# A change to a kernel

A Trainium2 kernel in Tile. Each change is traced through the code before it is run; then its result is given, and at the end why.

## The inputs

From the reference program:

~~~python
D_MODEL = 1024
BATCH = 1
SEQ = 256
DEPTH = 2
CHUNK = 64
EPS = 1e-6
ROPE_BASE = 10000.0
RET_HEADS = 4
RET_DIM = 128
RET_VDIM = 128
ATT_HEADS = 8
ATT_DIM = 64
ATT_LEFT_CHUNKS = 8
REL_CLIP = 128
REL_SIZE = CHUNK - 1 + REL_CLIP + 1
SB_HEADS = 16
SB_DIM = 64
SB_BLOCK = 128
N_EXPERTS = 16
N_GROUPS = 4
TOP_K = 2
D_EXPERT = 512
N_EVEN = (DEPTH + 1) // 2
N_ODD = DEPTH // 2
RET_W = RET_HEADS * RET_DIM
RET_VW = RET_HEADS * RET_VDIM
ATT_W = ATT_HEADS * ATT_DIM
EVEN_IN = 2 * RET_W + 2 * RET_VW + 3 * ATT_W
EVEN_MIX = RET_VW + ATT_W
EVEN_SPLITS = (RET_W, 2 * RET_W, 2 * RET_W + RET_VW, 2 * RET_W + 2 * RET_VW,
               2 * RET_W + 2 * RET_VW + ATT_W, 2 * RET_W + 2 * RET_VW + 2 * ATT_W)
SB_W = SB_HEADS * SB_DIM
ODD_IN = 3 * SB_W
HEAD_DIM = 64
N_A_LAYERS = DEPTH // 2
N_B_LAYERS = DEPTH - N_A_LAYERS
MEM_LEN = 256
MEM_HEADS = 4
MEM_W = MEM_HEADS * HEAD_DIM
RWKV_HEADS = (D_MODEL - MEM_W) // HEAD_DIM
RWKV_W = RWKV_HEADS * HEAD_DIM
BLOCK = 128
def setup_inputs(seed=0):
    out = dict(first_inputs(seed))
    for name, value in second_inputs(seed + 1).items():
        if name != "x":
            out[name + "_2"] = value
    return out
def setup_inputs(seed=0):
    import zlib
    import numpy as np
    out = dict(_drawn_inputs(seed))
    spreads = {}
    factors = {'att_q_norm_g': 8.0,
     'att_k_norm_g': 3.64,
     'ffn_pre_norm_2': 4.765,
     'mix_norm_2': 3.517,
     'ffn_post_norm_2': 5.769,
     'mem_norm_2': 8.0,
     'mem_q_norm_2': 8.0,
     'mem_k_norm_2': 8.0,
     'a_w_up_2': 5.368,
     'a_a0_2': 3.176,
     'a_kk_scale_2': 64.0,
     'a_k_a_2': 6.016,
     'a_lnx_g_2': 52.633,
     'a_lnx_b_2': 64.0,
     'b_q_norm_2': 8.0,
     'kv_norm_2': 22.355,
     'kv_k_norm_2': 21.697,
     'rel_bias_2': 17.36}
    for name, (base, spread) in spreads.items():
        noise = np.random.default_rng([zlib.crc32(name.encode()), seed]).standard_normal(out[name].shape)
        drawn = base * np.exp(spread * noise) if base else spread * noise
        out[name] = __import__('jax').numpy.asarray(drawn.astype(out[name].dtype))
    for name, factor in factors.items():
        out[name] = (out[name] * factor).astype(out[name].dtype)
    return out
~~~

## The kernel

This version passes the check below. Parts that the changes do not touch are left out, as marked.

~~~python
import itertools
import math
from contextlib import ExitStack, nullcontext
from types import SimpleNamespace
import numpy as np
import concourse.bass as bass
import concourse.tile as tile
from concourse import mybir
F32 = mybir.dt.float32
BF16 = mybir.dt.bfloat16
I32 = mybir.dt.int32
AF = mybir.ActivationFunctionType
OP = mybir.AluOpType
AX = mybir.AxisListType
NEG = -1e30
EPS = 1e-6
VEC = {}
def _vec_layout():
    n = 0
    for name, w in [
        ("c", 8), ("ada_b0", 48), ("ada_b1", 48), ("n1_0", 8), ("n1_1", 8), ("n2_0", 8), ("n2_1", 8),
        ("attq", 1), ("attk", 1), ("rb", 16), ("rw", 128),
        ("fpre0", 8), ("fpre1", 8), ("mix0", 8), ("mix1", 8), ("fpost0", 8), ("fpost1", 8),
        ("memn0", 8), ("memn1", 8), ("memq0", 1), ("memq1", 1), ("memk0", 1), ("memk1", 1),
        ("mu", 20), ("w0", 6), ("a0", 6), ("kks", 6), ("ka", 6), ("rk", 6), ("lnxg", 6), ("lnxb", 6),
        ("bq", 1), ("kvn", 8), ("kvk", 1),
    ]:
        VEC[name] = (n, w)
        n += w
    return n
NVEC = _vec_layout()
def _cols(v):
    return np.asarray(v).reshape(-1, 128).T
def _lay_a(w, cb=256):
    k, n = w.shape
    return w.reshape(k // 128, 128, n // cb, cb).transpose(2, 1, 0, 3).reshape(n // cb, 128, -1)
def _lay_b(w):
    k, n = w.shape
    return w.reshape(2, k // 256, 128, n // 512, 512).transpose(3, 0, 2, 1, 4).reshape(n // 256, 128, -1)
def _lay_d(w):
    k, n = w.shape
    b = w.reshape(k // 128, 128, n // 128, 128).transpose(2, 0, 1, 3).reshape(-1, 16, 128, 128)
    return b.transpose(0, 2, 1, 3).reshape(b.shape[0], 128, -1)
def _lay_k(w):
    return w.reshape(-1, 2, 128, 1024).transpose(0, 2, 1, 3).reshape(-1, 128, 2048)
def _pick(w, starts, n):
    return np.concatenate([w[:, s:s + n] for s in starts], 1)
def _consts():
    p = np.arange(128)[:, None]
    f = np.arange(128)[None, :]
    cm = np.stack([np.asarray(x, np.float32) for x in (p == f, -1.0 * (p >= f), f > p)], 1)
    t, s = p % 64, np.arange(64)[None, :]
    lv = [((t // (2 * n)) == (s // (2 * n))) & ((t // n) % 2 == 1) & ((s // n) % 2 == 0) for n in (1, 2, 4, 8, 16, 32)]
    l1t = ((t // 2) == (s // 2)) & (t % 2 == 0) & (s % 2 == 1)
    rm = [x.astype(np.float32) for x in lv[:1] + [x | (t == s) for x in lv[1:]] + [l1t, t < s]]
    t2 = np.concatenate([t < s, t <= s], 1)
    same = (p // 64) == (f // 64)
    rm += [t == s, t2, same, (p == f) - same / 64.0, (p // 64) == np.arange(2)[None, :]]
    rm = np.concatenate([np.asarray(x, np.float32) for x in rm], 1)
    inv = np.float32(10000.0) ** (-np.arange(0, 128, 2, dtype=np.float32) / np.float32(128))
    ang = np.arange(256, dtype=np.float32)[None, :] * inv[:, None]
    cos, sin = np.cos(ang), np.sin(ang)
    rope = np.stack([np.concatenate([cos, cos]), np.concatenate([sin, -sin])], 1).astype(np.float32)
    h = np.arange(4, dtype=np.float64)
    lg = np.log(1.0 - 2.0 ** (-5.0 - h))
    j = np.arange(128)[:, None, None]
    i = np.arange(256)[None, None, :]
    dec = np.exp(lg[None, :, None] * np.abs(i - j)) * ((j // 64) <= (i // 64)) * 128 ** -0.5
    return {
        "cm": cm.reshape(128, -1),
        "rm": np.concatenate([rm, np.zeros((128, 1024 - rm.shape[1]), np.float32)], 1),
        "rope": rope.reshape(128, -1),
        "dec": dec.astype(np.float32).reshape(128, -1),
    }
def _t5_buckets():
    d = np.arange(0, 256, dtype=np.int64)
    out = {}
    for dil in (1, 4, 16):
        dist = (d // dil) * dil
        df = np.maximum(dist, 1).astype(np.float32)
        large = 16 + (np.log(df / np.float32(16)) / np.float32(math.log(128.0)) * np.float32(16)).astype(np.int32)
        out[dil] = np.where(dist < 16, dist, np.minimum(large, 31))
    return out
def lay_out(inp):
    a = {k: np.asarray(v) for k, v in inp.items()}
    o = {}
    o["xT"] = a["x"][0].T.reshape(8, 128, 256).transpose(1, 0, 2).reshape(128, 2048)
    o["memT"] = a["mem_2"][0].T.reshape(8, 128, 256).transpose(1, 0, 2).reshape(128, 2048)
    vec = np.zeros((128, NVEC), np.float32)
    def put(name, v):
        s, w = VEC[name]
        vec[:, s:s + w] = v
    def two(v):
        return np.concatenate([v, v]).reshape(128, 1)
    put("c", _cols(a["c"][0]))
    for l in range(2):
        put(f"ada_b{l}", _cols(a["ada_b"][l]))
        put(f"n1_{l}", _cols(a["norm1_g"][l]))
        put(f"n2_{l}", _cols(a["norm2_g"][l]))
        put(f"fpre{l}", _cols(a["ffn_pre_norm_2"][l]))
        put(f"mix{l}", _cols(a["mix_norm_2"][l]))
        put(f"fpost{l}", _cols(a["ffn_post_norm_2"][l]))
        put(f"memn{l}", _cols(a["mem_norm_2"][l]))
        put(f"memq{l}", two(a["mem_q_norm_2"][l]))
        put(f"memk{l}", two(a["mem_k_norm_2"][l]))
    put("attq", two(a["att_q_norm_g"][0]))
    put("attk", two(a["att_k_norm_g"][0]))
    put("rb", np.broadcast_to(a["router_b"], (128, 16)))
    put("rw", a["router_w"].reshape(8, 128, 16).transpose(1, 0, 2).reshape(128, 128))
    order = [2304, 2432] + [768 * j + 128 * p for p in range(6) for j in range(3)]
    put("mu", _cols(_pick(a["a_shift_mu_2"], order, 128)))
    for n, k in [("w0", "a_w0_2"), ("a0", "a_a0_2"), ("kks", "a_kk_scale_2"), ("ka", "a_k_a_2"), ("lnxg", "a_lnx_g_2"), ("lnxb", "a_lnx_b_2")]:
        put(n, _cols(a[k][0]))
    put("rk", _cols(a["a_r_k_2"][0].reshape(-1)))
    put("bq", two(a["b_q_norm_2"][0]))
    put("kvn", _cols(a["kv_norm_2"]))
    put("kvk", two(a["kv_k_norm_2"]))
    o["vec"] = vec
    p = np.arange(128)[:, None]
    m = np.arange(256)[None, :]
    dist = 128 + p - m
    o["cbias"] = a["att_rel_bias"][0][:, np.clip(dist, -63, 128) + 63].transpose(1, 0, 2).reshape(128, -1)
    tb = np.full((128, 12, 256), NEG, np.float32)
    bk = _t5_buckets()
    for g, dil in enumerate((1, 4, 16)):
        ok = (dist >= 0) & (dist % dil == 0)
        if dil == 1:
            ok &= dist <= 128
        b = a["rel_bias_2"][bk[dil][np.clip(dist, 0, 255)]]
        for h in range(4):
            tb[:, 4 * g + h] = np.where(ok, b[:, :, 4 * g + h], np.float32(NEG))
    o["dbias"] = tb.reshape(128, -1)
    for l in range(2):
        w = a["ada_w"][l]
        o[f"ada{l}"] = w.reshape(8, 128, 3, 2048).transpose(2, 0, 1, 3).reshape(24, 128, 2048)
        o[f"eg{l}"] = np.concatenate([_lay_b(w) for w in a["exp_w_gate"][l]])
        o[f"eu{l}"] = np.concatenate([_lay_b(w) for w in a["exp_w_up"][l]])
        o[f"ed{l}"] = np.concatenate([_lay_a(w, 512) for w in a["exp_w_down"][l]])
        for s in ("pre", "post"):
            w = a[f"ffn_{s}_w_in_2"][l]
            gu = np.stack([w[:, :2816].reshape(1024, 22, 128), w[:, 2816:].reshape(1024, 22, 128)], 2)
            o[f"f{s}i{l}"] = _lay_a(gu.reshape(1024, 5632))
            o[f"f{s}o{l}"] = _lay_d(a[f"ffn_{s}_w_out_2"][l])
        o[f"memkv{l}"] = _lay_a(a["mem_w_kv_2"][l])
    w = a["even_w_in"][0]
    o["even_i"] = _lay_a(_pick(w, [256 * i for i in (0, 1, 2, 3, 4, 5, 6, 7, 8, 10, 12, 9, 11, 13)], 256))
# ... lines 147 to 164 left out
RWKV_LANES = 3
RWKV_BANKS = dict(pp=1, g0=(1, 1), g1=(1, 1), l0=2, l1=2, l2=2)
RWKV_ORDER = "M s0 s1 s2 p0 s3 m0 p1 s4 s5 p2 m1 s6 m2 s7 s8 p3 p4 s9 a3 a0 m3 m4 a1 p5 m5"
B_ORDER = "n M0 q2 M1 q1 q0 P1 P0"
B_OUT = 1, 0
B_BANKS = dict(pp=2, tn=1, a0=2, a1=2, x=1)
SHARED_ORDER = "012345"
LO_SHARED, LO_B = "VP", "PPP"
SHARED_BANKS = dict(pp=6, kp=(0, 6), x=2)
EVEN_ORDER = "g0 a g1 a a h0 a a h1 a"
ODD_ORDER = "3100"
ADA0 = ((0, 1, 0, 4), (0, 1, 4, 8), (0, 2, 0, 4), (0, 2, 4, 8), (1, 0, 0, 4), (1, 0, 4, 8))
ADA1 = ((1, 1, 0, 4), (1, 1, 4, 8), (1, 2, 0, 4), (1, 2, 4, 8))
LO_FIRST = ("V", "V")
LO_RWKV = "VP"
LO_FFN = "V"
ADA_ROOMS = "wa1 wa0 r r r w1 w2 w3"
ROOMS0, ROOMS1 = "wa0 wa1", "wa0 wa1"
MOE_ROOMS = "xl xh wa0 wa1 A B r C r D r mh ml"
OUT0, OUT1 = (2, 3, 0, 1), (2, 3, 0, 1)
LO_MOE = "PV"
AHEAD = 3
OVER = 4
LATE = (4, 4)
EVEN_BANKS = dict(pp=2, tn=1, ad=1, a0=2, a1=2)
ODD_BANKS = dict(pp=2, o=1, ad=1, z0=2, z1=2)
MOE_BANKS = dict(acc=4, g=2, x=2)
UNITS = {"A": 27, "B": 21, "C": 9, "P": 8}
C64 = slice(0, 64), slice(64, 128)
class Pair(tuple):
    def __new__(cls, both):
        p = super().__new__(cls, (both[:, 0], both[:, 1]))
        p.both = both
        return p
class Net:
    def __init__(self, ctx, tc, a):
        self.tc, self.nc, self.a = tc, tc.nc, a
        self.pool = ctx.enter_context(tc.tile_pool(name="sb", bufs=1))
        self.psum = ctx.enter_context(tc.tile_pool(name="ps", bufs=1, space=bass.MemoryType.PSUM))
        self.n = self.nlo = 0
        self.map, self.turn, self.ahead = {}, {}, {}
        self.lo_engines = [None, None]
        self.wtags, self.wturn, self.once = ["w0", "w1", "w2", "w3"], 0, []
    def tile(self, shape, tag, dt=F32, bufs=1):
        self.n += 1
        return self.pool.tile(list(shape), dt, tag=tag, bufs=bufs, name=f"{tag}_{self.n}")
    def use(self, **units):
        self.map = {}
        for cls, spec in units.items():
            at = 0
            for name, k in spec.items():
                if isinstance(k, tuple):
                    at, k = k
                self.map[name] = [f"{cls}{at + i}" for i in range(k)]
                at += k
                assert at <= UNITS[cls], (cls, name)
    def t(self, name, shape, dt=F32, bufs=2):
        if name not in self.map:
            return self.tile(shape, "s_" + name, dt, bufs)
        u = self.map[name]
        self.turn[name] = i = self.turn.get(name, -1) + 1
        return self.tile(shape, u[i % len(u)], dt)
    def ps(self, name, shape=(128, 512)):
        u = self.map[name]
        self.turn[name] = i = self.turn.get(name, -1) + 1
        self.n += 1
        return self.psum.tile(list(shape), F32, tag=u[i % len(u)], name=f"p{self.n}")
    def wload(self, src, tag=None):
# ... lines 233 to 237 left out
        if tag in self.map:
            parts = [self.t(tag, [128, 512]) for _ in range(4)]
            for i, p in enumerate(parts):
                self.nc.sync.dma_start(p, src[:, 512 * i:512 * i + 512])
            return parts.__getitem__
        if tag == "r":
            parts = [self.tile([128, 1024], n, bufs=3) for n in ("wh", "wl")]
            for i, p in enumerate(parts):
                self.nc.sync.dma_start(p, src[:, 1024 * i:1024 * i + 1024])
            return lambda k: parts[k // 2][:, k % 2 * 512:k % 2 * 512 + 512]
        t = self.tile([128, 2048], tag)
        self.nc.sync.dma_start(t, src)
        return lambda k: t[:, 512 * k:512 * k + 512]
    def raw(self, name, i):
        t = self.tile([128, 2048], self.wtags[self.wturn % len(self.wtags)])
        self.wturn += 1
        self.nc.sync.dma_start(t, self.a[name][i])
        return t
    def ws(self, name, i):
# ... lines 257 to 262 left out
        for h in range(2):
            hi, lo = (self.tile([128, 1024], n, F32R, 3) for n in ("wh", "wl"))
# ... lines 265 to 268 left out
    def v(self, name):
        s, w = VEC[name]
        return self.vec[:, s:s + w]
    def mm(self, out, lhsT, rhs, start, stop, **k):
        return self.nc.tensor.matmul(out, lhsT, rhs, start=start, stop=stop, skip_group_check=True, **k)
    def mm3(self, out, a, b, start, stop):
        self.mm(out, a[0], b[0], start, False)
        self.mm(out, a[0], b[1], False, False)
        self.mm(out, a[1], b[0], False, stop)
    def mm2(self, out, a, x, start, stop):
        self.mm(out[:, 0], a[1], x[0], start, False)
        self.mm(out, a[0], x.both, False, stop)
    def tr(self, out, x):
        p = x.shape[0]
        self.nc.tensor.transpose(out, x, self.ident[:p, :p])
    def split(self, src, hi, lo, eng=None):
        self.nc.scalar.activation(hi, src, AF.Copy)
        (eng or self.nc.vector).tensor_tensor(lo, src, hi.bitcast(F32), op=OP.subtract)
    def rsqrt(self, v, n, lane="", out=None):
        V = self.nc.vector
# ... lines 289 to 301 left out
    def prep(self, bank, gain=None, x=None, late=1):
        st = []
        def get():
            if not st:
                st.append(SimpleNamespace(gain=gain, x=None, n=0, late=late, ms=self.ps(bank, [128, 2]) if bank else None))
                if gain is not None:
                    st[0].x = x() if x else self.xtiles()
            return st[0]
        return get
    def xtiles(self):
        t = [self.tile([128, 4, 2, 256], n, F32R) for n in ("xh", "xl")]
        return [Pair(t[k // 4][:, k % 4]) for k in range(8)]
    def step(self, st, d, src=None):
        nc = self.nc
        st = st()
        src = self.xT[:, d] if src is None else src
        if st.ms is not None:
            sq = self.tile([128, 256], "sq" if st.n else "acc", bufs=3 if st.n else 1)
            nc.scalar.activation(sq, src, AF.Square)
            n, st.n = st.n, st.n + 1
            if n == 0:
                st.acc = sq
            elif n < 8 - st.late:
                nc.gpsimd.tensor_tensor(st.acc, st.acc, sq, op=OP.add)
            if n >= 7 - st.late:
                for t in range(2):
                    st.last = self.mm(st.ms[:, t:t + 1], (st.acc if n == 7 - st.late else sq)[:, t * 128:t * 128 + 128], self.ones1,
                                      n == 7 - st.late and t == 0, n == 7)
        if st.gain is not None:
            hi, lo = st.x[d]
            nc.scalar.activation(hi, src, AF.Copy, scale=st.gain[:, d:d + 1])
            nc.vector.scalar_tensor_tensor(lo, src, st.gain[:, d:d + 1], hi.bitcast(F32), op0=OP.mult, op1=OP.subtract)
    def fin(self, st, bank, wide=True):
        if hasattr(st, "rB"):
# ... lines 336 to 345 left out
        st.rB = self.tile([128, 256], "rB", bufs=2)
        nc.scalar.activation(st.rB, p.rearrange("p t z -> p (t z)"), AF.Copy)
    def modulated(self, st, gain, shift):
        nc = self.nc
        x = self.xtiles()
        for k in range(8):
            hi, lo = x[k]
            t = self.t("nx", [128, 256])
            nc.vector.tensor_tensor(t, self.xT[:, k], st.rB, op=OP.mult)
            nc.vector.tensor_scalar(t, t, gain[:, k:k + 1], shift[:, k:k + 1], op0=OP.mult, op1=OP.add)
            self.split(t, hi, lo)
        return x
    def proj_T(self, name, i, x, bank="pp"):
        w = self.ws(name, i)
        p = self.ps(bank, [128, 2, 256])
        for h in range(2):
            for b in range(2):
                for k in range(4):
                    c = k * 256 + b * 128
                    self.mm3(p[:, b], [y[:, c:c + 128] for y in w[h]], x[4 * h + k], h == b == k == 0, h == 1 and k == 3)
        return p
    def proj_Y(self, name, i, x, bank="pp"):
        w = self.ws(name, i)
        p = self.ps(bank, [128, 2, 256])
        for h in range(2):
            for t in range(2):
                for k in range(4):
                    self.mm3(p[:, t], [y[:, t * 128:t * 128 + 128] for y in x[4 * h + k]],
                             [y[:, k * 256:k * 256 + 256] for y in w[h]], h == t == k == 0, h == 1 and k == 3)
        return p
    def residual(self, name, mix, chunks, banks, after, gate=None):
# ... lines 377 to 392 left out
    def proj_steps(self, name, i, x, bank="pp"):
        w = self.ws(name, i)
        p = self.ps(bank, [128, 2, 256])
        for h in range(2):
            for b in range(2):
                for k in range(4):
                    c = k * 256 + b * 128
                    self.mm3(p[:, b], [y[:, c:c + 128] for y in w[h]], x[4 * h + k], h == b == k == 0, h == 1 and k == 3)
                    if k % 2:
                        yield
        return p
    def partial(self, name, mix, c, bank):
        w = self.ws(name, c)
        for d in range(0, 8, 2):
            p = self.ps(bank, [128, 2, 256])
            for h in range(2):
                for i in range(2):
                    e = 128 * (d + i)
                    self.mm3(p[:, i], [y[:, e:e + 128] for y in w[h]], mix[2 * c + h], h == i == 0, h == 1)
                yield
            self.nc.vector.tensor_tensor(self.xT[:, d:d + 2], p, self.xT[:, d:d + 2], op=OP.add)
    def head_norm(self, ps, r=None, bufs=None):
        V = self.nc.vector
# ... lines 416 to 435 left out
    def turned(self, x, bank):
        p = self.ps(bank, [128, 2, 256])
        for t in range(2):
            for i in range(2):
                self.tr(p[:, i, t * 128:t * 128 + 128], x[:, t, i * 128:i * 128 + 128])
        return p
    def channels(self, x, gain, dst, bank="tn"):
        self.nc.scalar.activation(dst, self.turned(x, bank), AF.Copy, scale=gain)
    def attend(self, groups, bias, causal, hi, lo, lanes, room=None):
        nc = self.nc
        V = nc.vector
        G = len(groups)
        for t in range(2):
            L = lanes[t % len(lanes)]
            J = 1 if causal and t == 0 else 2
# ... lines 451 to 453 left out
            else:
                P = self.t("P" + L, [128, 2, G, kw])
                Ps = [P[:, h] for h in range(2)]
            src = list(Ps)
            first = 0
            for n, b in bias:
# ... lines 460 to 464 left out
                for h, p in enumerate(ps):
                    if b is None:
                        src[h] = p
                    else:
                        V.tensor_tensor(Ps[h][:, first:first + n], p, b(h)[:, :, 256 - kw:], op=OP.add)
# ... lines 470 to 472 left out
            for h in range(2):
                V.tensor_reduce(m[:, h:h + 1], src[h].rearrange("p g k -> p (g k)"), axis=AX.X, op=OP.max, negate=True)
                nc.scalar.activation(Ps[h], src[h], AF.Exp, bias=m[:, h:h + 1], accum_out=sm[:, h:h + 1])
            V.reciprocal(rs, sm)
            blocks = [(h, g, j) for h in range(2) for g in range(G) for j in range(J)]
            PT = {}
            for b0 in range(0, len(blocks), 4):
# ... lines 480 to 483 left out
                T = self.t("PT" + L, [128, 4, 128])
# ... lines 485 to 497 left out
    def setup(self):
        nc = self.nc
        V = nc.vector
        self.vec = self.tile([128, NVEC], "vec")
        nc.sync.dma_start(self.vec, self.a["vec"])
        self.cm = self.tile([128, 3, 128], "cm")
        nc.sync.dma_start(self.cm, self.a["cm"].rearrange("p (m f) -> p m f", f=128))
        self.ident, self.negsuf, self.later = (self.cm[:, i] for i in range(3))
        self.ones1 = self.tile([128, 1], "ones1")
        V.memset(self.ones1, 1.0)
        self.xT = self.tile([128, 8, 256], "xT")
        self.pcol = self.tile([128, 12], "pcol")
        nc.gpsimd.iota(self.pcol, pattern=[[128, 12]], base=0, channel_multiplier=1, allow_small_or_imprecise_dtypes=True)
        self.e64 = self.tile([128, 16], "e64")
        nc.gpsimd.iota(self.e64, pattern=[[64, 16]], base=0, channel_multiplier=0, allow_small_or_imprecise_dtypes=True)
        self.down16 = self.tile([128, 16], "down16")
        nc.gpsimd.iota(self.down16, pattern=[[-1, 16]], base=16, channel_multiplier=0, allow_small_or_imprecise_dtypes=True)
    def load(self, t, src):
        self.nc.sync.dma_start(t, src)
        return t
    def mixed(self):
        t = [self.tile([128, 4, 2, 256], n, F32R) for n in ("mh", "ml")]
        return [Pair(t[k // 4][:, k % 4]) for k in range(8)]
    def ada(self, l, r, k0, k1, tags):
        nc = self.nc
        if k0 == 0:
            if r == 0:
                self.mod[l] = self.tile([128, 48], f"mod{l}")
# ... lines 526 to 533 left out
        t = self.tile([128, 512], "BX")
# ... lines 535 to 541 left out
    def silu_c(self):
        nc = self.nc
        th = self.tile([128, 8], "cth")
        nc.scalar.activation(th, self.v("c"), AF.Tanh, scale=0.5)
        nc.vector.scalar_tensor_tensor(th, th, 1.0, self.v("c"), op0=OP.add, op1=OP.mult)
        self.cact = self.tile([128, 8], "cact")
        nc.vector.tensor_scalar(self.cact, th, 0.5, None, op0=OP.mult)
        self.mod = {}
    def mod_gain(self, l, i, g):
        o = self.t("mg", [128, 8])
        self.nc.vector.scalar_tensor_tensor(o, self.mod[l][:, 8 * i:8 * i + 8], 1.0, g, op0=OP.add, op1=OP.mult)
        return o
    def even_mixer(self, x, mix, aside):
        nc = self.nc
        V = nc.vector
        def part(name, i, tag):
            return self.load(self.t(tag, [128, 2, 256]), self.a[name].rearrange("p (g a b) -> p g a b", a=2, b=256)[:, i])
        gq = self.gain8("attq")
        once = []
        def attention(g):
            q, k = (self.t(n, [128, 2, 256]) for n in ("q", "k"))
            self.channels(self.head_norm(self.proj_Y("even_i", 8 + 3 * g, x)), gq, q)
            self.channels(self.head_norm(self.proj_Y("even_i", 9 + 3 * g, x)), self.v("attk"), k)
            av = self.t("av", [128, 2, 256])
            nc.scalar.activation(av, self.proj_Y("even_i", 10 + 3 * g, x), AF.Copy)
            for i in range(2):
                pr = 2 * g + i
                cb = part("cbias", pr, "cb")
                nc.gpsimd.memset(cb[0:64, :, 192:], NEG)
                self.attend([(q[:, i], k[:, i], lambda h, j, i=i, av=av: av[:, j, 128 * i + 64 * h:128 * i + 64 * h + 64])],
                            [(1, lambda h, cb=cb: cb[:, h:h + 1])], True, *mix[4 + pr], ("a0", "a1"))
        def retention(hp):
# ... lines 574 to 577 left out
            L = f"a{hp}"
# ... lines 579 to 606 left out
            for t in range(2):
                for h in range(2):
                    c = slice(128 * h, 128 * h + 128)
                    self.mm(p[:, t, h], sT[h][:, t * 128:t * 128 + 128], rv[:, 0, c], True, t == 0)
                    if t:
                        self.mm(p[:, t, h], sT[h][:, 256:], rv[:, 1, c], False, True)
            sq = self.t("hsq", [128, 512]).rearrange("p (a d) -> p a d", d=128)
            nc.scalar.activation(sq, p.rearrange("p t h d -> p (t h) d"), AF.Square)
# ... lines 615 to 632 left out
    def odd_mixer(self, x, mix, aside):
        nc = self.nc
        V = nc.vector
# ... lines 636 to 642 left out
        def project(g):
            q, k, v = (self.t(n, [128, 2, 256]) for n in ("q", "k", "v"))
            V.tensor_scalar(q, self.proj_T("odd_i", 3 * g, x), 0.125, None, op0=OP.mult)
            yield
            copied = nc.scalar.activation(k, self.proj_T("odd_i", 3 * g + 1, x), AF.Copy)
            if g == 0:
                with self.tc.issue_after(copied.ins):
                    made["table"] = nc.scalar.preload_act_table_set("natural_log_exp_and_others")
            yield
            V.tensor_copy(v, self.proj_Y("odd_i", 3 * g + 2, x))
            made[g] = q, k, v
            yield
        for _ in project(0):
            pass
        for g in range(4):
            q, k, v = made[g]
            more = project(g + 1) if g < 3 else iter(())
            for i in range(2):
                next(more, None)
                L = f"z{i}"
                zs = [self.ps(L, [128, 384]) for h in range(2)]
                for z, s in zip(zs, C64):
                    self.mm(z[:, :256], k[s, i, :128], q[s, i], True, False)
                for z, s in zip(zs, C64):
                    self.mm(z[:, 256:], k[s, i, 128:], q[s, i, 128:], False, False)
                aa = []
                for h, z in enumerate(zs):
                    zd = z.rearrange("p (b t) -> p b t", t=128)[:, 0::2]
                    self.mm(zd, one, never, False, False)
                    e = self.t(f"e{L}", [128, 384])
                    s = self.t(f"f{L}", [128, 384])
                    nc.scalar.activation(e, z, AF.Abs)
                    with self.tc.issue_after(made["table"].ins):
                        nc.scalar.activation(e, e, AF.Exp, scale=-1.0)
                        nc.scalar.activation(e, e, AF.Ln, bias=1.0)
                    V.scalar_tensor_tensor(s, z, 0.0, e, op0=OP.max, op1=OP.add)
                    self.mm(z, self.negsuf, s, False, False)
                    self.mm(z[:, 128:256], neg1, s[:, 256:], False, True)
                    nc.scalar.activation(e, z, AF.Exp)
                    aa.append(e)
# ... lines 683 to 691 left out
    def route(self, st, gain, shift):
        nc = self.nc
        V = nc.vector
# ... lines 695 to 703 left out
        for t in range(2):
            for k in range(8):
                with self.tc.issue_after(st.last.ins) if k % 2 else nullcontext():
                    self.mm(p[:, t], self.xT[:, k, t * 128:t * 128 + 128], rwg[:, k], k == 0, k == 7)
        self.fin(st, "x", False)
        pt = self.t("rlt", [128, 2, 16])
        for t in range(2):
# ... lines 711 to 713 left out
        def take(n):
            b = next(b for b in room if b[1] + n <= 512)
            b[1] += n
            return b[0][:, b[1] - n:b[1]]
        def s(n=16):
            return take(2 * n).rearrange("p (t n) -> p t n", t=2)
# ... lines 720 to 734 left out
        def first_max(x, n):
            m = s(1)
            V.tensor_reduce(m, x, axis=AX.X, op=OP.max)
            e = s(n)
            V.tensor_tensor(e, x, m.to_broadcast([128, 2, n]), op=OP.is_equal)
            V.tensor_tensor(e, e, self.down16[:, None, 16 - n:].to_broadcast([128, 2, n]), op=OP.mult)
            V.tensor_reduce(m, e, axis=AX.X, op=OP.max)
            V.tensor_tensor(e, e, m.to_broadcast([128, 2, n]), op=OP.is_equal)
            return e
# ... lines 744 to 756 left out
        self.mm(pr[:, 0], later16, both[:, 0], True, True)
        self.mm(pr[:, 1], ones16, both[:, 0], True, False)
        self.mm(pr[:, 1], later16, both[:, 1], False, True)
        self.mm(pr[:, 2], ones16, both[:, 0], True, False)
        self.mm(pr[:, 2], ones16, both[:, 1], False, True)
        nth = take(32).rearrange("p (t e) -> p t e", t=2)
        V.scalar_tensor_tensor(nth, pr[:, :2], 1.0, both, op0=OP.add, op1=OP.mult)
        info = s(4)
        def finish():
# ... lines 766 to 802 left out
            V.tensor_copy(ctl[:, 8:9], x[:, 1, 15:16])
            rows = []
            for i in range(2):
                p = self.ps("x", [128, 4, 128])
                for j in range(4):
                    self.tr(p[:, j], info[:, j % 2, 2 * i + j // 2:2 * i + j // 2 + 1].to_broadcast([128, 128]))
                t = self.t("rows", [128, 2, 256])
                nc.scalar.activation(t.rearrange("p i c -> p (i c)"), p.rearrange("p j z -> p (j z)"), AF.Copy)
                rows += [t[:, 0], t[:, 1]]
            return rows, ctl
        return nth, info, finish, logits
    def picked(self, bs, nth, dt=F32R):
        n = 2 * len(bs)
        ohs = []
        for t in range(2):
            oh = self.t("oh", [128, 256], dt)[:, :64 * n]
            last = self.nc.vector.tensor_tensor(oh.rearrange("p (e s) -> p e s", s=64), self.iota1[:, None, :].to_broadcast([128, n, 64]),
                                                nth[:, t, 2 * bs[0]:2 * bs[0] + n][:, :, None].to_broadcast([128, n, 64]), op=OP.is_equal)
            ohs.append(oh)
        return ohs, last
    def picked_over(self, b, info):
        V = self.nc.vector
        ohs = []
        for t in range(2):
            rel = self.t("rel", [128, 2], bufs=4)
            V.tensor_scalar(rel, info[:, t, 0:2], float(-128 * b), None, op0=OP.add)
            first = self.t("oh1", [128, 128])
            V.tensor_scalar(first, self.iota, rel[:, 0:1], None, op0=OP.is_equal)
            oh = self.t("oh", [128, 256], F32R)[:, :128]
            V.scalar_tensor_tensor(oh, self.iota, rel[:, 1:2], first, op0=OP.is_equal, op1=OP.add)
            ohs.append(oh)
        return ohs
    def gather(self, ohs, hY, gain, shift, bank, room):
        n = ohs[0].shape[-1]
        per = 512 // n
        xg = []
        for q in range(0, 8, per):
            p = self.ps(bank, [128, per, n])
            for j in range(per):
                c = (q + j) * 128
                for t in range(2):
                    parts = hY[t]
                    for i, part in enumerate(parts):
                        self.mm(p[:, j], part[c // 512][:, c % 512:c % 512 + 128], ohs[t], j == t == i == 0, t == 1 and i == len(parts) - 1)
            for j in range(per):
                k = q + j
                if n == 256 or k % 2 == 0:
                    room_k = self.t(room, [128, 256])
                x = room_k if n == 256 else room_k[:, k % 2 * 128:k % 2 * 128 + 128]
                self.nc.scalar.activation(x, p[:, j], AF.Identity, bias=shift[:, k:k + 1], scale=gain[:, k:k + 1])
                xg.append(x)
        return xg
    def scatter_matrix(self, b, rows):
        nc = self.nc
        V = nc.vector
        pc = self.pcol[:, b:b + 1]
        w1, w2 = self.t("sw1", [128, 256]), self.t("sw2", [128, 256])
        V.scalar_tensor_tensor(w1, rows[0], pc, rows[2], op0=OP.is_equal, op1=OP.mult)
        V.scalar_tensor_tensor(w2, rows[1], pc, rows[3], op0=OP.is_equal, op1=OP.mult)
        nc.gpsimd.tensor_tensor(w1, w1, w2, op=OP.add)
        wc = self.t("wc", [128, 1])
        V.tensor_reduce(wc, w1, axis=AX.X, op=OP.add)
        one = self.t("sw3", [128, 256])
        V.tensor_scalar(one, rows[0], pc, None, op0=OP.is_equal)
        sc = self.t("sc", [128, 256], F32R)
        V.scalar_tensor_tensor(sc, rows[1], pc, one, op0=OP.is_equal, op1=OP.add)
        return sc, wc
    def hidden(self, xg, wsrc):
        nc = self.nc
        V = nc.vector
        gu = []
        for nm in ("eg", "eu"):
            p = self.ps("g")
            for h in range(2):
                w = [wsrc(nm, e, h) for e in range(2)]
                for k in range(4):
                    for e in (1, 0):
                        kk = 4 * h + k
                        self.mm(p[64 * e:64 * e + 64], xg[kk][:, 64 * e:64 * e + 64], w[e](k), kk == 0, kk == 7)
            gu.append(p)
        th = self.t("th", [128, 512])
        nc.scalar.activation(th, gu[0], AF.Tanh, scale=0.5)
        V.scalar_tensor_tensor(th, th, 1.0, gu[0], op0=OP.add, op1=OP.mult)
        V.tensor_tensor(th, th, gu[1], op=OP.mult)
        return th
    def down(self, th, wsrc, wc):
        nc = self.nc
        V = nc.vector
        p = self.ps("x", [128, 4, 128])
        for f in range(4):
            self.tr(p[:, f], th[:, f * 128:f * 128 + 128])
        hT = self.t("heT", [128, 4, 128])
        nc.scalar.activation(hT, p, AF.Copy)
        out = []
        for n in range(2):
            w = [wsrc("ed", e, n) for e in range(2)]
            p = self.ps("g")
            for f in range(4):
                for e in (1, 0):
                    self.mm(p[64 * e:64 * e + 64], hT[:, f, 64 * e:64 * e + 64], w[e](f), f == 0, f == 3)
            hi, lo = self.t("yh", [128, 512], F32R), self.t("yl", [128, 512], F32R)
            nc.scalar.activation(hi, p, AF.Copy, scale=wc)
            V.scalar_tensor_tensor(lo, p, wc, hi.bitcast(F32), op0=OP.mult, op1=OP.subtract)
            out.append((hi, lo))
        return out
    def scatter(self, y, sc, acc, first, last):
        for d in range(8):
            c = d % 4 * 128
            for part in range(2):
                self.mm(acc[d // 2][:, d % 2], y[d // 4][part][:, c:c + 128], sc, first and d % 2 == part == 0, last and part == 1)
    def moe(self, l, st, after, ahead):
        nc = self.nc
        V = nc.vector
        xT = self.xT
        gate, shift = self.mod[l][:, 40:48], self.mod[l][:, 24:32]
        gain = self.mod_gain(l, 4, self.v(f"n2_{l}"))
        nth, info, finish, logits = self.route(st, gain, shift)
        hY, exact = [], []
        for t in range(2):
            h = []
            for half in range(2):
                p = self.ps("acc", [128, 512])
                with self.tc.issue_after(st.last.ins):
                    for k in range(4):
                        self.tr(p[:, 128 * k:128 * k + 128], xT[:, 4 * half + k, t * 128:t * 128 + 128])
                h.append(self.t("hY", [128, 512]))
                with self.tc.issue_after(logits.ins):
                    nc.scalar.activation(h[-1], p, AF.Copy, scale=st.r[:, t:t + 1])
            hY.append([h])
        ohs, last = self.picked([0], nth, F32)
        xg = {0: self.gather(ohs, hY, gain, shift, "acc", "xg0")}
        with self.tc.issue_after(last.ins):
            for t in range(2):
                exact.append([[self.t(n, [128, 512], F32R) for half in range(2)] for n in ("hYh", "hYl")])
                for half in range(2):
                    self.split(hY[t][0][half], exact[t][0][half], exact[t][1][half])
            rows, ctl = finish()
        self.once = ["yh", "yl"]
        i = self.wturn % 4
        self.wtags = [f"w{(i + 'ABCD'.index(t)) % 4}" if t in "ABCD" else t for t in MOE_ROOMS.split()]
        self.wturn = 0
        def static(b):
            return lambda nm, e, h: self.wload(self.a[f"{nm}{l}"][2 * (2 * b + e) + h])
        spare = itertools.cycle(["mh", "ml", "xl", "xh"])
        def dynamic(g):
            regs = {}
            def load(nm, e, h):
                if e not in regs:
                    regs[e] = nc.values_load(ctl[0:1, g + e:g + e + 1], engines=(mybir.EngineType.SP,), min_val=0, max_val=30,
                                             skip_runtime_bounds_check_because="min with 15, times 2")
                return self.wload(self.a[f"{nm}{l}"][bass.ds(regs[e] + h, 1)].rearrange("o p c -> (o p) c"), next(spare))
            return load
        def gather(*bs):
            x = self.gather(self.picked(bs, nth)[0], exact, gain, shift, "x", "xg")
            for j, b in enumerate(bs):
                xg[b] = [y[:, 128 * j:128 * j + 128] for y in x]
        def gather_over(b):
            xg[b] = self.gather(self.picked_over(b, info), exact, gain, shift, "x", "xg0")
        acc = [self.ps("acc", [128, 2, 256]) for i in range(4)]
        late = None
        for b in range(8):
            sc, wc = self.scatter_matrix(b, rows)
            th = self.hidden(xg[b], static(b))
            if late:
                self.scatter(*late, acc, b == 1, False)
            if b % 2 == 0:
                gather(*range(b + 1, min(b + 3, 8)))
            if b == OVER - 1:
                gather_over(8)
            late = self.down(th, static(b), wc), sc
            if b == OVER:
                self.scatter(*late, acc, False, False)
                late = None
                n = nc.values_load(ctl[0:1, 8:9], min_val=0, max_val=7, skip_runtime_bounds_check_because="at most 7 of 512 tokens' groups of 64")
                for o in range(8, 12):
                    with self.tc.If(n > 2 * o - 16):
                        if o > 8:
                            gather_over(o)
                        sco, wco = self.scatter_matrix(o, rows)
                        src = dynamic(2 * o - 16)
                        self.scatter(self.down(self.hidden(xg[o], src), src, wco), sco, acc, False, False)
        self.scatter(*late, acc, False, True)
        self.wtags = ["w0", "w1", "w2", "w3"]
        self.wturn = 0
        for key in ahead:
            self.ahead[key] = self.raw(*key)
        for d in range(8):
            V.scalar_tensor_tensor(xT[:, d], acc[d // 2][:, d % 2], gate[:, d:d + 1], xT[:, d], op0=OP.mult, op1=OP.add)
            after(d)
    def first_layer(self, l, st, nxt):
        nc = self.nc
        xT = self.xT
        if l == 0:
            self.use(A=dict(cb=4, dec=2, rope=1, rq=1, rk=1, rv=1, rg=1, av=2, hn=2, hsq=1, q=2, k=2, sT=2, Pa0=1, Pa1=1, PTa0=1, PTa1=1,
                            me0=(4, 4), me1=(8, 4), me2=(18, 4), me3=(22, 4)),
                     B=dict(ra=2, rb=2, nx=8), C=dict(oa0=1, oa1=1), P=EVEN_BANKS)
            self.mem_kv()
            for k in range(0, 8, 2):
                nc.sync.dma_start(xT[:, k:k + 2], self.a["xT"].rearrange("p (k t) -> p k t", k=8)[:, k:k + 2])
            for d in range(8):
                self.step(st, d)
            self.silu_c()
            self.ada(0, 0, 0, 8, ADA_ROOMS.split())
        else:
            self.use(A=dict(q=2, k=2, v=2, ez0=2, ez1=2, fz0=2, fz1=2), B=dict(nx=8),
                     C=dict(neg1=1, one=1, never=1),
                     P=ODD_BANKS)
        st = st()
        self.fin(st, "tn" if l == 0 else "o")
        V, P = self.nc.vector, self.nc.gpsimd
        self.lo_engines = [dict(V=V, P=P)[c] for c in LO_FIRST[l]]
        key = (("even_i", dict(g0=8, g1=11, h0=0, h1=1)[EVEN_ORDER[:2]]), ("odd_i", 0))[l]
        self.ahead[(*key, "split")] = self.ws(*key)
        x = self.modulated(st, self.mod_gain(l, 1, self.v(f"n1_{l}")), self.mod[l][:, 0:8])
        mix = self.mixed()
        if l == 0:
            jobs = iter(ADA0)
            self.even_mixer(x, mix, lambda: self.ada(*next(jobs), ROOMS0.split()))
        else:
            jobs = iter(ADA1)
            self.odd_mixer(x, mix, lambda: self.ada(*next(jobs), ROOMS1.split()))
        st = self.prep("z1" if l else "a1", late=LATE[0])
        order, banks = (OUT1, ("pp", "pp", "o", "ad")) if l else (OUT0, ("pp", "pp", "tn", "a0"))
        self.residual("odd_o" if l else "even_o", mix, order, banks, lambda d: self.step(st, d), self.mod[l][:, 16:24])
        st = st()
        self.use(A=dict(rt=2, rows=2, hY=4, hYh=4, hYl=4, yh=4, th=2, yl=4, heT=1),
                 B=dict(xg=8, xg0=4, oh=2, sw1=2, sw2=2, sw3=1, sc=2),
                 C=dict(iota=1, c16=1, rwg=1, rlt=1, row=1, both=1, oh1=1, row1=1),
                 P=MOE_BANKS)
        self.lo_engines = [dict(V=V, P=P)[c] for c in LO_MOE]
        self.iota = self.t("iota", [128, 128])
        nc.gpsimd.iota(self.iota, pattern=[[1, 128]], base=0, channel_multiplier=0, allow_small_or_imprecise_dtypes=True)
        self.iota1 = self.t("row1", [128, 64])
        nc.gpsimd.iota(self.iota1, pattern=[[1, 64]], base=1, channel_multiplier=0, allow_small_or_imprecise_dtypes=True)
        self.c16 = self.t("c16", [128, 256], BF16)
        nc.gpsimd.memset(self.c16[:, :128], 1.0)
        nc.gpsimd.tensor_copy(self.c16[:, 128:], self.later)
        self.moe(l, st, lambda d: self.step(nxt, d), [(("odd_i", "fprei0")[l], i) for i in range(AHEAD)])
    def hx(self, f):
        return Pair(self.t("hx", [128, 2, 256], F32R))
    def ffn(self, st, wi, wo, after):
        nc = self.nc
        V = nc.vector
        xT = self.xT
        self.fin(st, "x")
        hid = []
        mh = self.mixed()
        for i in range(22):
            w = self.ws(wi, i)
            p = [self.ps("pp", [128, 2, 256]) for _ in range(2)]
            for h in range(2):
                for b in range(2):
                    for k in range(4):
                        c = k * 256 + b * 128
                        self.mm2(p[b], [y[:, c:c + 128] for y in w[h]], st.x[4 * h + k], h == k == 0, h == 1 and k == 3)
            g, u, th = (self.t(n, [128, 256]) for n in ("fg", "fu", "fth"))
            nc.scalar.activation(g, p[0][:, 1], AF.Copy)
            V.tensor_tensor(g, p[0][:, 0], g, op=OP.add)
            nc.gpsimd.tensor_tensor(g, g, st.rB, op=OP.mult)
            nc.scalar.activation(th, g, AF.Tanh, scale=0.5)
            nc.scalar.activation(u, p[1][:, 1], AF.Copy)
            V.tensor_tensor(u, p[1][:, 0], u, op=OP.add)
            nc.gpsimd.tensor_tensor(u, u, st.rB, op=OP.mult)
            V.scalar_tensor_tensor(th, th, 1.0, g, op0=OP.add, op1=OP.mult)
            V.tensor_tensor(th, th, u, op=OP.mult)
            hid.append(mh[i] if i < 8 else self.hx(i))
            self.split(th, *hid[i], nc.gpsimd)
        w = None
        for d in range(8):
            p = self.ps("pp", [128, 2, 256])
            for f in range(22):
                n = d * 22 + f
                if n % 16 == 0:
                    w = self.ws(wo, n // 16)
                c = (n % 8) * 128
                self.mm2(p, [y[:, c:c + 128] for y in w[n % 16 // 8]], hid[f], f == 0, f == 21)
            V.scalar_tensor_tensor(xT[:, d], p[:, 1], 0.25, xT[:, d], op0=OP.mult, op1=OP.add)
            V.scalar_tensor_tensor(xT[:, d], p[:, 0], 0.25, xT[:, d], op0=OP.mult, op1=OP.add)
            after(d)
    def mem_kv(self):
        nc = self.nc
        mT, other = (self.tile([128, 8, 256], n) for n in ("ml", "mh"))
        self.load(mT, self.a["memT"].rearrange("p (k t) -> p k t", k=8))
        ws = [[self.wload(self.a[f"memkv{l}"][i], f"me{2 * l + i}") for i in range(2)] for l in range(2)]
        st = self.prep("ad", late=7)
        for d in range(8):
            self.step(st, d, mT[:, d])
            for l, to in enumerate((other, mT)):
                nc.scalar.activation(to[:, d], mT[:, d], AF.Copy, scale=self.v(f"memn{l}")[:, d:d + 1])
        st = st()
        self.fin(st, "ad", False)
        self.kv = self.tile([128, 2, 4, 256], "kv")
        for l, x in enumerate((other, mT)):
            ps = []
            for i, w in enumerate(ws[l]):
                p = self.ps(f"a{i}", [128, 2, 256])
                for t in range(2):
                    for k in range(8):
                        self.mm(p[:, t], x[:, k, t * 128:t * 128 + 128], w(k // 2)[:, k % 2 * 256:k % 2 * 256 + 256], t == k == 0, k == 7)
                ps.append(p)
            kT, v = self.kv[:, l, :2], self.kv[:, l, 2:]
            k = self.head_norm(ps[0], st.r)
            for t in range(2):
                nc.scalar.activation(v[:, t], ps[1][:, t], AF.Copy, scale=st.r[:, t:t + 1])
            self.memory[l] = kT, v
            self.channels(k, self.v(f"memk{l}"), kT)
    def gain8(self, name):
        g = self.t("g8", [128, 1])
        self.nc.vector.tensor_scalar(g, self.v(name), 0.125, None, op0=OP.mult)
        return g
    def mem_attend(self, q, kv, mix, lanes, pairs=(0, 1)):
        k, v = kv
        for pr in pairs:
            self.attend([(q[:, pr], k[:, pr], lambda h, j, pr=pr: v[:, j, 128 * pr + 64 * h:128 * pr + 64 * h + 64])], [(1, None)],
                        False, *mix[pr], lanes)
    def rwkv(self, st, mix, partial, memory, tags):
        nc = self.nc
        V = nc.vector
        def chunks(y):
            return y.rearrange("p (c t) -> p c t", t=64)
        rB = st.rB
        m1, m2 = (self.t("rm", [128, 512]) for _ in range(2))
        for i, m in enumerate((m1, m2)):
            self.load(m, self.a["rm"][:, 512 * i:512 * i + 512])
        def lvl(i):
            return m1[:, 64 * i:64 * i + 64][:, None, :].to_broadcast([128, 4, 64])
# ... lines 1129 to 1131 left out
        w1 = self.tile([128, 2048], tags[0])
# ... lines 1133 to 1141 left out
        wa = self.tile([128, 2048], "wa1")
        room = itertools.cycle([self.t("rkv", [128, 256]) for _ in range(8)] + [wa[:, 256 * i:256 * i + 256] for i in range(8)])
        bx = self.tile([128, 1024], "BX")
        BKs, wide, both, sets, ready = [], [], [], [], {}
        for i in range(3):
            BK = [self.t("BK", [128, 2, 2, 128]) for _ in range(2)]
# ... lines 1148 to 1158 left out
            w = self.tile([128, 2048], tags[1 + i])
# ... lines 1160 to 1204 left out
        def prep(pr):
            n, L = pr % 3, f"g{pr % 2}"
            KR, X, gg, bo = sets[pr % 4]
            KR = KR.rearrange("p (c t) -> p c t", t=128)
            X = X.rearrange("p (c h v) -> p c h v", h=2, v=64)
# ... lines 1210 to 1249 left out
            BK = BKs[n]
# ... lines 1251 to 1268 left out
        def pair(pr):
            L = f"l{pr % RWKV_LANES}"
            BK = BKs[pr % 3]
# ... lines 1272 to 1283 left out
            T, XB, NT, TT = both[pr % 2]
# ... lines 1285 to 1295 left out
            PQ = []
# ... lines 1297 to 1345 left out
            TT = self.t("TX" + L, [128, 256]).rearrange("p (c t) -> p c t", t=64)
# ... lines 1347 to 1349 left out
            for ch in range(4):
                p = self.ps(L, [128, 64])
                for h, s in enumerate(C64):
                    if ch:
                        self.mm(p[s], KR[:, ch, :64], S[:, h], True, False)
                    self.mm(p[s], PQ[ch][:, h, :64], X[:, ch, h], ch == 0, True)
                V.tensor_copy(Rp[:64, 0], p[:64])
# ... lines 1357 to 1367 left out
                for h, s in enumerate(C64):
                    if ch:
                        self.mm(py[s], S[:, h], KR[:, ch, 64:], True, False)
                    self.mm(py[s], X[:, ch, h], PQ[ch][:, h, 64:], ch == 0, True)
                if ch < 3:
# ... lines 1373 to 1412 left out
    def b_mixer(self, st, dkv, kv, after):
        nc = self.nc
        src = self.a["dbias"].rearrange("p (r h k) -> p r h k", h=2, k=256)
        db = self.tile([128, 4, 2, 256], "mh")
        self.load(db, src[:, :4])
        more = self.tile([128, 2048], "ml")
        db2 = more[:, :1024].rearrange("p (r h k) -> p r h k", h=2, k=256)
        self.load(db2, src[:, 4:])
        wide, bx = self.tile([128, 2048], "wa1"), self.tile([128, 1024], "BX")
        rooms = (wide[:, :768], wide[:, 768:1536]), (more[:, 1024:1792], bx[:, :768])
# ... lines 1423 to 1431 left out
        for what in B_ORDER.split():
# ... lines 1433 to 1435 left out
            P = int(what[1])
# ... lines 1437 to 1446 left out
    FFN_A = dict(fu=(6, 2), hx=(9, 14))
    FFN_B = dict(fg=(16, 3), fth=2)
    def second_block(self, st):
# ... lines 1450 to 1454 left out
        self.use(A=dict(rm=2, lora=2, shs=1, shd=1, BK=6, KR=3, X=3, **{x + f"l{i}": 2 if x == "PQ" else 1 for i in range(RWKV_LANES) for x in ("PQ", "BKr")}),
                 B=dict(lo=2, rkv=8, q=4, ysq=1, gg=1, bo=1, **{f"TXl{i}": 1 for i in range(RWKV_LANES)}),
                 C=dict(wide=6, ol0=1), P=RWKV_BANKS)
# ... lines 1458 to 1465 left out
        def memory(hn, hsq, q):
            q = q.rearrange("p (i t) -> p i t", i=2)
            m["PM"], m["PTM"], m["M"], m["oM"] = m["PQl1"], m["BKrl1"], m["l1"], m["ol0"]
            self.channels(self.head_norm(self.proj_Y("a_in", 10, st.x), st.r, bufs=(hn, hsq)), self.gain8("memq0"), q, "M")
            yield
            for pr in range(2):
                self.mem_attend(q, self.memory[0], mix[6:], ("M",), (pr,))
                yield
# ... lines 1474 to 1481 left out
        def after(d):
            self.step(kx, d)
            self.step(nx2, d)
# ... lines 1485 to 1501 left out
def program(net):
    net.setup()
    net.memory = {}
    first, second, third = net.prep("tn"), net.prep("g", late=LATE[1]), net.prep("g", net.v("fpre0"), late=LATE[1])
    net.first_layer(0, first, second)
    net.first_layer(1, second, third)
    net.second_block(third)
def kernel(**inputs):
    import concourse.bacc as _bacc
    from concourse.bass_utils import run_bass_kernel_spmd as _run
    nc = _bacc.Bacc("TRN2", target_bir_lowering=False, num_devices=1, dynamic_dma_scratch_size=1024)
    arrays = lay_out(inputs)
    aps = {n: nc.dram_tensor(n, v.shape, mybir.dt.from_np(v.dtype), kind="ExternalInput").ap() for n, v in arrays.items()}
    aps["out"] = nc.dram_tensor("out", (128, 8, 256), F32, kind="ExternalOutput").ap()
    with tile.TileContext(nc, schedule_with_timeline_sim=True) as tc:
        with ExitStack() as ctx:
            program(Net(ctx, tc, aps))
    r = _run(nc, [arrays], core_ids=[0])
# ... lines 1520 to 1522 left out
~~~

## The check

Each version is built for the chip and then run in the instruction-level simulator with its race detector on. The run must end, and the outputs must be finite and agree with the reference within bounds. A version can fail by a data race, a semaphore race, a deadlock, NaN or inf, wrong values, a read of memory that it has not written, or a refusal by the build. The simulator fills memory that was never written with NaN and refuses most reads of bytes that still belong to an earlier tile. Tile gives a tile its slot at its first write; tiles of one tag take their slots in the order in which the code first writes them, while other ready work may be reordered; a deadlock over slots is found when the kernel is built.

## Change 1, to the kernel above

~~~diff
--- before.py
+++ after.py
@@ -1,3 +1,4 @@
+import contextlib
 import itertools
 import math
 from contextlib import ExitStack, nullcontext
@@ -974,8 +975,10 @@
                 self.scatter(*late, acc, False, False)
                 late = None
                 n = nc.values_load(ctl[0:1, 8:9], min_val=0, max_val=7, skip_runtime_bounds_check_because="at most 7 of 512 tokens' groups of 64")
-                for o in range(8, 12):
-                    with self.tc.If(n > 2 * o - 16):
+                with contextlib.ExitStack() as nest:
+                    for o in range(8, 12):
+                        if o < 10:
+                            nest.enter_context(self.tc.If(n > 2 * o - 16))
                         if o > 8:
                             gather_over(o)
                         sco, wco = self.scatter_matrix(o, rows)
~~~

### Trace

1. Hunk 1 adds `import contextlib`; it touches no buffer. Hunk 2 replaces four sequential `with self.tc.If(n > 2 * o - 16)` blocks for o = 8..11 by an `ExitStack` named `nest`. For o = 8 and 9 a condition is entered (`n > 0`, `n > 2`), and both stay open until the stack closes after o = 11. For o = 10 and 11 no condition is entered. Tags written inside: `xg0`, `sw1`, `sw2`, `sw3`, `sc`, `wc`, `oh`, `oh1`, `rel`, `th`, `heT`, `yh`, `yl`, the weight tags `mh`, `ml`, `xl`, `xh`, banks `g`, `x`, `acc`, and the SP registers of `values_load`.

2. Names. The file imports `ExitStack` and `nullcontext` by name; `contextlib.ExitStack` needs the new import, which is present. `nest` collides with nothing printed in `moe`.

3. Control flow by value of n (0..7). Before: o=8 runs for n>0, o=9 for n>2, o=10 for n>4, o=11 for n>6. After: n=0 runs none; n=1,2 enters the outer If, runs o=8 and skips the inner one; n of 3 or more runs o=8, 9, 10 and 11. So n=3 or 4 adds blocks 10 and 11, and n=5 or 6 adds block 11.

4. Do the added blocks give wrong sums? Block o has `pc = self.pcol[:, o:o+1]`, with `pcol` of 12 columns, so 10 and 11 are in range: values 1280..1535. `scatter_matrix` forms `is_equal(rows, pc)`; a slot with no token gives zero columns in `sc` and `wc` = 0. `down` then scales p by `wc` = 0, so `hi` and `lo` are 0 if p is finite. `picked_over` for an unused block matches nothing, the gather is 0, and x equals `shift`, finite. The hidden values are finite. The scatter adds 0.

5. Weight indices of unused groups: `dynamic(2*o-16)` reads `ctl[0:1, g+e]`, g = 4 and 6, so columns 4..7; `ctl[:, 8:9]` is n. The `skip_runtime_bounds_check_because` text says "min with 15, times 2" with max 30, so an unused group's expert index is clamped to a valid expert. The code in `finish` that fills `ctl` is left out, but a text clamp at 15 makes sense only for groups past the used ones. Before the change, o=8 with n=1 already read column 1 of an unused group, so such columns are used. Weights are finite and DRAM access stays in bounds.

6. Partial groups: does a half-used block 9 (n=3) matter? It was run before in the same form. Nothing alters there.

7. Nesting of Ifs. The Bass and Tile text says an `If` schedules everything inside as a discrete unit. Here the second `If` sits inside the first, with o=8's work before it. Does the enclosing exit order hold? `ExitStack` closes last entered first, so the inner If ends, then the outer one. Both end before `self.scatter(*late, ...)`? After the loop `b` continues with 5, and the inner `with` has ended with the `b == OVER` branch. That closes.

8. Condition operand: `n` is loaded once with no `engines` limit, outside both Ifs; `n > 2` inside the first reads the same value. Registers for `regs[e]` are two per o on SP. Formerly each If body held two; now the inner body holds o=9,10,11, six loads, two live at once if released by liveness, and eight in all in the nest otherwise. Could registers run out? Bacc allocates registers; the printed lines give no limit that eight exceed.

9. Tile slots across the If edges. Tiles first written inside an If and released inside it: `spare` is a fresh cycle per kernel layer, with `mh, ml, xl, xh`, bufs=1. Each o calls `src` 4 times in `eg`/`eu` for each name and 4 for `ed`, 12 loads, in turn over 4 tags. Within one o: `hidden` takes two loads per h, used by matmuls before the tag returns four loads later. No load is held past four more allocations. In the merged inner body loads of o=10 wait on matmuls of o=9, which do not depend on them. No cycle. `xg0=4` over 128-wide blocks: 4 tiles of paired halves per gather; `gather_over(o)` rewrites them after `hidden(xg[o-1])` was traced. `xg[8]` was gathered at b=3 before the If, read in the outer body; `xg[9]` reuses the slots inside the inner If. The release of `xg[8]`'s tiles now falls in the outer body while the inner write waits on it: the reader is earlier on the same path, and the skip path runs no such write.

10. `late` tiles: `sc`, two slots, and `yh`/`yl`, four tiles each. `down` of o writes two `yh`; scatter of o reads them before o+2 reuse. `late = None` leaves none held over the Ifs.

11. PSUM accumulation: the scatters of o=8..11 pass `first=False, last=False` on `acc`; extra zero-adding matmuls set no bits anew and clear none. `g` and `x` banks rotate two slots within the body and `down`'s first matmul has `start` true.

12. Weighing: the only behavioural change is extra zero-weight work, harmless under the index clamp. The riskiest access is the dynamic load at columns 4..7 for unused groups, closed by the `min_val=0, max_val=30` line and its clamp. The remaining risk is nested `If` support in the builder; Tile lists a loop built as a cascade of nested ifs, which supports it. A pass is forecast.

Verdict before the run: it passes the check (chance of passing: 80 in 100).

### Result

The version deadlocked.

~~~text
DeadlockException: Deadlock detected!
Tile B8_726_3535 (needed by I-3505, BassTileConditionalBlock from kernel.py::978) is waiting for a slot of tag 'B8' of pool 'sb' (bufs=1); all of that tag's slots are held by B8_629_3099.
If the tiles on a line above must be live at the same time, raise bufs= for their tag or give some of them another tag.
  line 1519, in kernel: with tile.TileContext(nc, schedule_with_timeline_sim=True) as tc:
~~~

## Trying a fix

The message says that B8_726_3535, needed by the conditional block opened at line 978, waits for the only slot of B8, held by B8_629_3099. In class B, `xg=8` takes B0 to B7, so B8 is the first unit of `xg0`. `gather_over(8)` at b = 3 writes the holder before any condition; `hidden(xg[8], src)` reads it inside the outer If. `gather_over(9)` in the inner If writes B8 again. The likely wait is circular: the tile from outside is released only after the whole outer block, which needs the slot. The `nest.enter_context` line put reader and next writer into one block. A repair must give blocks 9 to 11 other slots. The four `hY` units suit: their last reads are the splits before the loop, and B is full at 21.

~~~diff
--- before.py
+++ after.py
@@ -959,5 +959,5 @@
                 xg[b] = [y[:, 128 * j:128 * j + 128] for y in x]
         def gather_over(b):
-            xg[b] = self.gather(self.picked_over(b, info), exact, gain, shift, "x", "xg0")
+            xg[b] = self.gather(self.picked_over(b, info), exact, gain, shift, "x", "xg0" if b == 8 else "hY")
         acc = [self.ps("acc", [128, 2, 256]) for i in range(4)]
         late = None
~~~

Each overflow gather writes four [128, 256] tiles, which fit the four [128, 512] `hY` units, so class A stays at 27. Tiles of blocks 9 to 11 are written and read in the inner body alone, and `xg[8]` may stay held until the outer block ends. The risk left is the inner body's reuse of one-slot tags such as `heT` and `sw3`, whose block 8 tiles begin and end in the outer body; that should be free by then. Registers are a smaller risk. Chance of passing: 73 in 100.

The patched version passed the check.

The run confirms that four other slots for the gathers of blocks 9 to 11 are enough; the patched version was not run on a chip. It does not show which of the two nested blocks waited, nor when the tile of `xg[8]` is released. The patch cures the fault for the check and takes back nothing of the change: both conditions stay nested and `gather_over(8)` stays early. It ties the `hY` units to the overflow gathers too. Two sentences of the try need correcting. Line 978 is the line `with contextlib.ExitStack() as nest:`, at whose end both conditions close; the conditions are opened by `nest.enter_context`, three lines below. And other slots for blocks 9 to 11 are not the only possible repair: `gather_over(8)` could move into the outer condition, so that its tiles begin and end in the outer body as the one-slot `heT` tile of block 8 does. That would give up the early gather, and it was not tried.

## Why change 1 failed

The deciding rule is Tile's: an `If` is scheduled as one discrete unit. A tile written before the block and read in it keeps its slot against any tile that the same block has to write there. Before the change the `If` of o = 8 closed before the `If` of o = 9 opened, so the `xg0` slots came free between two units.

On a chip. The build stops while the instructions are being ordered, so no program exists and nothing reaches a chip.

The trace in hindsight. Step 9 reached the right tile and closed it wrongly: "the reader is earlier on the same path, and the skip path runs no such write." It assumed that reader and writer inside the outer block are ordered one by one when slots are given. Step 7 had already quoted that an `If` is a discrete unit, but tested only the exit order. `xg0=4`, the call `gather_over(8)` at b = 3 and the open `nest` are all printed, so the two steps together were enough to see the fault.

Step 12's "the only behavioural change is extra zero-weight work" is false, because block boundaries moved too. Its appeal to nested ifs shows that nesting is allowed, which the patched version bears out, not that the slots suffice. The counts of twelve loads, eight register loads and four `xg0` tiles hold. In step 4, "zero columns in `sc`" should be zero rows, since slots lie on the partitions of `sc`; the argument does not change. The zero-weight argument of steps 4 and 5 is not contradicted: the patched version also runs 9, 10 and 11 under `n > 2`. The printed lines do not show whether the check's inputs make n that large, so the pass alone does not prove that argument.

To carry over. When a change merges or nests Tile `If` blocks, list each tile written before the block and read inside it or after it, and check that no tile first written in that same block needs its slot.
